# A change to a kernel

A Trainium2 kernel in raw Bass. Each change is traced through the code before it is run; then its result is given, and at the end why.

## The inputs

From the reference program:

~~~python
D_MODEL = 1024
BATCH = 1
SEQ = 512
DEPTH = 2
HEAD_DIM = 64
SB_HEADS = 4
MLA_HEADS = 4
RWKV_HEADS = 8
SB_WIDTH = SB_HEADS * HEAD_DIM
MLA_WIDTH = MLA_HEADS * HEAD_DIM
RWKV_WIDTH = RWKV_HEADS * HEAD_DIM
MIX_WIDTH = SB_WIDTH + MLA_WIDTH + RWKV_WIDTH
MLA_Q_LORA = 192
MLA_KV_LORA = 128
MLA_NOPE_DIM = 64
MLA_ROPE_DIM = 32
MLA_V_DIM = HEAD_DIM
ROPE_THETA = 10000.0
RWKV_DECAY_LORA = 64
RWKV_AAA_LORA = 64
RWKV_GATE_LORA = 128
RWKV_GN_EPS = 64e-5
SB_COLS = 3 * SB_WIDTH
MLA_COLS = MLA_Q_LORA + MLA_KV_LORA + MLA_ROPE_DIM
RWKV_COLS = 3 * RWKV_WIDTH + RWKV_DECAY_LORA + RWKV_AAA_LORA + RWKV_GATE_LORA
IN_COLS = SB_COLS + MLA_COLS + RWKV_COLS
D_FF = 2816
CONV_WIDTH = 3
Q_BLOCK = 128
LN_EPS = 1e-5
RMS_EPS = 1e-6
DEEPNORM_ALPHA = (2 * DEPTH) ** 0.25
DEEPNORM_BETA = (8 * DEPTH) ** -0.25
N_MIXERS = 2
N_LAYERS_A = (DEPTH + N_MIXERS - 1) // N_MIXERS
N_LAYERS_B = DEPTH // N_MIXERS
LRU_WIDTH = D_MODEL
LRU_HEADS = 4
CONV_WIDTH_2 = 4
LRU_C = 8.0
def setup_inputs(seed=0):
    out = dict(first_inputs(seed))
    for name, value in second_inputs(seed + 1).items():
        if name != "x":
            out[name + "_2"] = value
    return out
def setup_inputs(seed=0):
    import zlib
    import numpy as np
    out = dict(_drawn_inputs(seed))
    spreads = {}
    factors = {'mla_q_norm': 8.0,
     'mla_kv_norm': 8.0,
     'rwkv_w2': 8.0,
     'rwkv_a0': 7.211,
     'rwkv_k_k': 5.611,
     'rwkv_k_a': 4.78,
     'rwkv_gn_g': 8.0,
     'rwkv_gn_b': 8.0,
     'ffn_conv_b': 8.0,
     'norm_mix_g_2': 3.414,
     'lru_b_y_2': 8.0,
     'lru_b_in_2': 5.911,
     'lru_conv_b_2': 5.516,
     'lru_b_a_2': 8.0,
     'lru_b_x_2': 8.0,
     'lru_b_out_2': 22.199,
     'norm_ffn_g_2': 3.641,
     'pool_scale_2': 4.137}
    for name, (base, spread) in spreads.items():
        noise = np.random.default_rng([zlib.crc32(name.encode()), seed]).standard_normal(out[name].shape)
        drawn = base * np.exp(spread * noise) if base else spread * noise
        out[name] = __import__('jax').numpy.asarray(drawn.astype(out[name].dtype))
    for name, factor in factors.items():
        out[name] = (out[name] * factor).astype(out[name].dtype)
    return out
~~~

## The kernel

This version passes the check below. Parts that the changes do not touch are left out, as marked.

~~~python
from contextlib import ExitStack, contextmanager
import numpy as np
import concourse.bass as bass
from concourse import mybir
F32 = mybir.dt.float32
F32R = mybir.dt.float32r
I32 = mybir.dt.int32
ALU = mybir.AluOpType
ACT = mybir.ActivationFunctionType
AX_X = mybir.AxisListType.X
P = 128
S = 512
D = 1024
KT = D // P
# ... lines 15 to 32 left out
C_WO = 26
C_FFN = []
_s = C_WO + KT
# ... lines 36 to 40 left out
C_Y, C_IN, C_AX, C_OUT, C_F0 = 0, 8, 16, 20, 28
# ... lines 42 to 49 left out
class Place:
    def __init__(self, pair0, use0, special):
        self.pair0, self.use0, self.special = pair0, use0, special
    def chunk(self, s, i=0):
        return self.pair0 * 2 + s + i * 2
    def landed(self, s, i=0):
        return (self.pair0 + s // 2 + i + 1) * 16
    def use(self, s, i=0):
# ... lines 58 to 110 left out
class Chain:
# ... lines 112 to 116 left out
        wait = self.apart or type(self.eng).wait_ge
        wait(self.eng, self.sem, self.base + self.n)
    @contextmanager
    def loop(self, count, calls):
        base, n = self.base, self.n
        with self.eng.Fori(0, count) as i:
# ... lines 123 to 126 left out
def build(nc, x_in, stream, mod_stream, vecs1, vecs2, consts, out):
    ctx = ExitStack()
    with ctx:
# ... lines 130 to 159 left out
        norm_sum = at("norm_sum", [P, S], krv_at)
        norm_sq = at("norm_sq", [P, S], krv_at + 2048)
        sq = at("sq", [P, 2, S], krv_at + 4096)
# ... lines 163 to 250 left out
        dbank = [ctx.enter_context(nc.psum_tensor(f"dense{i}", [P, S], F32)) for i in range(2)]
        aux = [ctx.enter_context(nc.psum_tensor(f"aux{i}", [P, S], F32)) for i in range(6)]
# ... lines 253 to 268 left out
        pe_chunk = sem("pe_chunk")
# ... lines 270 to 275 left out
        dve_chain, act_chain, pool_chain = sem("dve_chain"), sem("act_chain"), sem("pool_chain")
        sq_ready, sums_tile, sums_pe = sem("sq_ready"), sem("sums_tile"), sem("sums_pe")
        var_ready, sd_ready, stat_ready, rows_pe = (sem("var_ready"), sem("sd_ready"),
                                                    sem("stat_ready"), sem("rows_pe"))
        n_mul, n_aff = sem("n_mul"), sem("n_aff")
# ... lines 281 to 341 left out
        def _(sp):
# ... lines 343 to 360 left out
            first = C_FFN[0][0]
            with sp.Fori(0, DEPTH) as layer:
                n0 = layer * LC + 2
                with sp.Fori(0, first // 2) as i:
# ... lines 365 to 367 left out
                with sp.Fori(0, MODS) as i:
                    for j in range(2):
                        load(n0 + first + i * 2 + j, j)
# ... lines 371 to 373 left out
                with sp.Fori(0, (LC - first) // 2 - MODS) as i:
                    for j in range(2):
                        load(n0 + first + 2 * MODS + i * 2 + j, j)
            with sp.Fori(0, LC2 // 2 - 1) as i:
# ... lines 378 to 384 left out
        def _(pe):
            def split_product(o, w, w_rows, k_rhs, first, last):
# ... lines 387 to 389 left out
                pe.matmul(o, a, h, start=first, stop=False)
                pe.matmul(o, a, l, start=False, stop=False)
                return pe.matmul(o, b, h, start=False, stop=last)
            def dense(pl, s, i, h, l, tiles=KT, tile_sem=None, tile_at=0, part=None):
                slot = s % 2
                pe.wait_ge(lo_done, pl.chunk(s, i) + 1)
# ... lines 396 to 401 left out
                if k == tiles - 1:
                    m.then_inc(pe_chunk, 1)
            def section(pl, s, count, h, l, tiles=KT, tile_sem=None, tile_at=0, extra=None,
                        late=None, part=None):
                for j in range(2):
                    dense(pl, s + j, 0, h, l, tiles, tile_sem if j == 0 else None, tile_at, part)
                    if late:
                        late(j)
                if count > 2:
                    with pe.Fori(1, count // 2) as i:
                        for j in range(2):
                            dense(pl, s + j, i, h, l, tiles)
                            if extra:
# ... lines 415 to 426 stand in the diff
                    for t in range(BLOCKS):
                        m = pe.matmul(aux[4 + n][:, t * P:(t + 1) * P],
                                      stat[:, 2 + n, t:t + 1].to_broadcast([P, P]),
                                      const("ident"), start=True, stop=True)
                m.then_inc(rows_pe, 1)
            def latent(L, pl):
                pe.wait_ge(in_landed, 32)
                pe.wait_ge(csq_ready, L + 1)
                pe.matmul(aux[0][:], const("ones"), csq[:, 0, :], start=True, stop=False)
                pe.matmul(aux[0][:], const("ones", slice(0, 64)), csq[0:64, 1, :],
                          start=False, stop=True)
                pe.matmul(aux[1][:], const("ones"), csq[:, 2, :], start=True, stop=True)\
                  .then_inc(c_ms, 1)
# ... lines 440 to 444 left out
                pe.wait_ge(lo_done, pl.chunk(C_UP + 1) + 1)
# ... lines 446 to 468 left out
                m.then_inc(pe_chunk, 2)
            def attention(L, pl):
# ... lines 471 to 508 left out
                def lora(n):
                    if n == 0:
                        pe.wait_ge(lo_done, pl.chunk(C_LORA) + 1)
                        pe.wait_ge(ll_ready, L * 2 + 2)
                    if n < 2:
                        pe.wait_ge(bank_free[n], pl.use(C_WO + n))
# ... lines 515 to 519 left out
                    split_product(dbank[n % 2][:], (slot, col), r, (xh[r, t, :], xl[r, t, :]),
                                  True, True).then_inc(lora_pe if n < 11 else pe_chunk, 1)
# ... lines 522 to 556 left out
            def recurrence_block(B, b, half):
# ... lines 558 to 561 left out
                for n, src in enumerate((Bh, K, V)):
                    for p in range(4):
                        m = pe.transpose(aux[n][:, p * P:(p + 1) * P], src[:, p, :],
# ... lines 565 to 608 left out
                for h in range(8):
                    pe.matmul(aux[0][:, h * 64:(h + 1) * 64], nT[:, 4 * (h % 2) + h // 2, :],
                              tV[:, h * 64:(h + 1) * 64], start=(h == 0), stop=False,
                              skip_group_check=True)
                for c in range(2):
# ... lines 614 to 616 left out
                    for p in range(4):
                        m = pe.matmul(aux[0][rows, p * P:(p + 1) * P], A[:, p, rows],
                                      s_in[:, p, :], start=False, stop=(p == 3),
                                      skip_group_check=True)
                    m.then_inc(u0_pe, 1)
                    for p in range(4):
                        cols = slice(p * P, (p + 1) * P)
                        pe.matmul(aux[2][:, cols], tK[rows, cols], tV[rows, cols],
                                  start=(p == 0), stop=False, skip_group_check=True)
# ... lines 626 to 633 left out
                    for p in range(4):
                        cols = slice(p * P, (p + 1) * P)
                        m = pe.matmul(aux[2][:, cols], tB[rows, cols], uu[rows, cols],
                                      start=False, stop=(p == 3), skip_group_check=True)
                    m.then_inc(s_pe, 1)
                for p in range(4):
# ... lines 640 to 642 left out
                    pe.matmul(o, uu[:, cols], lbT[:, p:p + 5:4, :], start=(p % 2 == 0),
                              stop=False, skip_group_check=True)
                    pe.matmul(o, tV[:, cols], lkT[:, p:p + 5:4, :], start=False, stop=False,
                              skip_group_check=True)
                    for c in range(2):
                        t = slice(64 * c, 64 * c + 64)
                        m = pe.matmul(o[:, :, t], st[:, (2 * half + c) % 4, p, :],
                                      R_now[:, p, t].unsqueeze(1).to_broadcast([P, 2, 64]),
                                      start=False, stop=(p % 2 == 1 and c == 1),
                                      skip_group_check=True)
                    if p % 2:
                        m.then_inc(y_pe, 1)
            def group_norm(L, pl):
                for q in range(2):
# ... lines 657 to 661 left out
                    dense(pl, C_WO + q, 0, xh, xl, part=range(4))
# ... lines 663 to 668 left out
            with pe.Fori(0, DEPTH) as L:
# ... lines 670 to 675 left out
                with pe.Fori(0, 2) as i:
# ... lines 677 to 679 left out
                section(pl, C_WO, KT, xh, xl, tile_sem=mixl_ready, tile_at=L * 8,
# ... lines 681 to 690 left out
                for g, tiles in enumerate(GROUPS1):
                    up, down = C_FFN[g]
# ... lines 693 to 695 left out
                    late = section(pl, down, KT, hidh, hidl, tiles, tile_sem=hidl_ready,
# ... lines 697 to 703 left out
            for h in range(4):
                pe.wait_ge(lo_done, pl.chunk(C_AX + h) + 1)
# ... lines 706 to 713 left out
                m.then_inc(pe_chunk, 1)
            section(pl, C_OUT, KT, xh, xl, tile_sem=xl_ready, tile_at=48)
            norm_sums(5, 6)
            H1 = H0 + 8
            def ffn2(c0, xl_at, hid_at):
                section(pl, c0, 8, xh, xl, tile_sem=xl_ready, tile_at=xl_at)
                section(pl, c0 + 8, 8, hidh, hidl, tile_sem=hidl_ready, tile_at=hid_at)
                with pe.Fori(1, GROUPS2) as g:
                    pg = Place(pl.pair0 + g * 8, [pl.use0[0] + g * 8, pl.use0[1] + g * 8],
                               pl.special)
                    with pe.Fori(0, 4) as i:
                        for j in range(2):
                            dense(pg, c0 + j, i, xh, xl)
                    for j in range(2):
                        dense(pg, c0 + 8 + j, 0, hidh, hidl, 8,
                              hidl_ready if j == 0 else None, hid_at + g * 8)
                    with pe.Fori(1, 4) as i:
                        for j in range(2):
                            dense(pg, c0 + 8 + j, i, hidh, hidl)
            ffn2(C_F0, 56, H1)
            norm_sums(6, 7)
            for c in range(2):
                pe.wait_ge(lo_done, pl.chunk(C_POOL + c) + 1)
# ... lines 737 to 744 left out
                m.then_inc(pe_chunk, 1)
            norm_sums(7, 8)
            ffn2(C_F1, 72, H1 + 32)
            norm_sums(8, 9)
        @block.scalar
        def _(act):
            chain = Chain(act, act_chain)
            def prepare(pl, s, i=0, lead=False):
                slot = s % 2
                act.wait_ge(w_landed[slot], pl.landed(s, i))
                if not lead:
                    act.wait_ge(pe_chunk, pl.chunk(s, i) - 1)
                act.activation(wh[:, slot].rearrange("p k m -> p (k m)"), raw[:, slot, :],
                               ACT.Copy).then_inc(hi_done, 1)
            def done(pl, s, i=0, more=True):
                if more:
# ... lines 761 to 770 stand in the diff
            def split_hi(dst, src):
                act.activation(dst, src, ACT.Copy).then_inc(xh_ready, 1)
            def layer_norm(k, g, b, then=None):
                norm_stats(k)
                for m in range(KT):
                    act.wait_ge(n_mul, 8 * k + m + 1)
                    act.activation(x[:, m, :], nt[:, m % 2, :], ACT.Identity,
                                   scale=vec(g, m), bias=vec(b, m)).then_inc(n_aff, 1)
# ... lines 779 to 787 stand in the diff
                if m in (0, 3):
                    prepare(place1(0), m % 2, 0, True)
            act.wait_ge(in_landed, 32)
            act.activation(cond[:], pv2[:, V2["c"]:V2["c"] + 8], ACT.Sigmoid)\
               .then_inc(cond_sig, 1)
            lam = pv2[:, V2["lam"]:V2["lam"] + 8]
            chain(act.activation(small[:, 0, :], lam, ACT.Abs))
            chain(act.activation(small[:, 0, :], small[:, 0, :], ACT.Exp, scale=-1.0))
            act.activation(small[:, 1, :], small[:, 0, :], ACT.Ln, bias=1.0).then_inc(lam_a, 1)
            def projections(L, pl):
                act.wait_ge(vecs_ready, L + 1)
                def keep_own(s, i, dst, col):
                    done(pl, s, i)
                    act.activation(dst, dbank[s % 2][:], ACT.Copy,
                                   scale=one_minus[:, bass.ds(col, 1)]).then_inc(shift_a, 1)
                for j in range(2):
                    keep_own(C_WAG + j, 0, wag[:, j, :], j)
                with act.Fori(0, 6) as i:
# ... lines 806 to 812 stand in the diff
                    done(pl, s)
                    act.activation(dst, dbank[s % 2][:], ACT.Copy)\
                       .then_inc(bank_free[s % 2], 1)
            def latent(L, pl):
                for s in (C_UP - 1, C_UP - 2):
                    act.wait_ge(bank_free[s % 2], pl.use(s) + 1)
                act.activation(csq[:, 0, :], cq[:, 0, :], ACT.Square)
                act.activation(csq[0:64, 1, :], cq[0:64, 1, :], ACT.Square)
                act.activation(csq[:, 2, :], ckv[:], ACT.Square).then_inc(csq_ready, 1)
                act.wait_ge(c_var, L + 1)
                act.activation(crs[:], crs[:], ACT.Ln).then_inc(c_sd, 1)
                act.wait_ge(c_sd, L * 2 + 1)
                act.activation(crs[:], crs[:], ACT.Exp, scale=-0.5).then_inc(c_sd, 1)
                act.wait_ge(vtok_pe, L + 1)
# ... lines 827 to 829 left out
                for n, (dst, src) in enumerate(((xh[:, 4, :], cq[:, 0, :]),
# ... lines 831 to 833 left out
                    act.activation(dst, src, ACT.Copy).then_inc(ch_ready, 1)
# ... lines 835 to 842 left out
                for s in (C_UP, C_UP + 1):
                    done(pl, s)
# ... lines 845 to 847 left out
            def attention(L, pl):
# ... lines 849 to 881 left out
                def lora_out(n):
                    p, src = n // 3, dbank[n % 2][:]
                    if n < 11:
                        act.wait_ge(lora_pe, L * 11 + n + 1)
                    else:
                        act.wait_ge(pe_chunk, pl.chunk(C_LORA) + 1)
                    if n % 3 == 0:
                        if p >= 2:
                            act.wait_ge(cum_ready, L * 4 + p - 1)
                        a = act.activation(decay[:, p % 2, :], src, ACT.Sigmoid,
                                           bias=vec("w0", p))
                    elif n % 3 == 1:
                        a = act.activation(aa[:, p, :], src, ACT.Sigmoid, bias=vec("a0", p))
                    else:
                        a = act.activation(gg[:, p, :], src, ACT.Copy)
                    a.then_inc(lora_read, 1)
                weights(0)
                for u in range(NU):
# ... lines 900 to 910 left out
                    if u == LORA_AT[-1] + 2:
                        done(pl, C_LORA)
# ... lines 913 to 926 left out
            def recurrence_block(B, b, last):
# ... lines 928 to 938 left out
                if not last:
# ... lines 940 to 944 left out
                if not last:
                    stage_block(b + 1, "A")
                for q in range(2):
                    act.wait_ge(y_pe, B * 2 + q + 1)
                    for g in range(2):
                        r = slice(64 * g, 64 * g + 64)
                        src = aux[3 + q][r, :].rearrange("q (p g t) -> q p g t", p=2, g=2)
                        a = act.activation(yy[r, 2 * q:2 * q + 2, bass.ts(b, P)],
                                           src[:, :, g, :], ACT.Copy)
                    a.then_inc(y_read, 1)
            def group_norm(L):
                for q in range(2):
                    for r in range(2):
                        k = L * 4 + 2 * q + r + 1
                        act.wait_ge(yc_ready, k)
                        act.activation(ysq[:, r, :], yc[:, r, :], ACT.Square)\
# ... lines 961 to 982 left out
            with act.Fori(0, DEPTH) as L:
                pl = place1(L)
                projections(L, pl)
                latent(L, pl)
                attention(L, pl)
                recurrence_inputs(L, pl)
                act.wait_ge(khat_ready, L + 1)
                act.wait_ge(rhat_ready, L + 1)
                stage_block(0, "KRV", False)
                act.wait_ge(bhat_ready, L + 1)
                stage_block(0, "B")
                act.wait_ge(hats_ready, L + 1)
                stage_block(0, "A")
                with act.Fori(0, BLOCKS - 1) as b:
# ... lines 997 to 1006 stand in the diff
                    with act.Fori(0, tiles) as i:
                        t = L * 22 + 8 * g + i
                        done(pl, up, i)
                        act.wait_ge(ua_zero, L + 1)
                        act.wait_ge(conv_done, t)
                        act.activation(ua[:, 2:S + 2], dbank[0][:], ACT.Copy)\
                           .then_inc(bank_free[0], 1)
                        act.wait_ge(conv_done, t + 1)
                        act.activation(gel[:], cv[:], ACT.Gelu, bias=vec("conv_b", 8 * g + i))\
# ... lines 1016 to 1026 stand in the diff
            act.wait_ge(n_aff, 32)
            def modulated(k, scale, bias, hi=True):
                act.wait_ge(fold_ready, 1)
                norm_stats(k)
                for m in range(KT):
                    act.wait_ge(n_mul, 8 * k + m + 1)
                    act.activation(nt[:, m % 2, :], nt[:, m % 2, :], ACT.Identity,
                                   scale=scale(m), bias=bias(m)).then_inc(n_aff, 1)
                    if hi:
                        act.wait_ge(n_aff, 8 * k + m + 1)
                        split_hi(xh[:, m, :], nt[:, m % 2, :])
            modulated(4, lambda m: small[:, 4, m:m + 1], lambda m: mod[:, 0, m:m + 1])
            with act.Fori(0, 4) as i:
                for j in range(2):
                    m = i * 2 + j
                    done(pl, C_Y + j, i)
                    act.activation(gate[:, m, :], dbank[j][:], ACT.Gelu_apprx_tanh,
                                   bias=vec2("b_y", m)).then_inc(bank_free[j], 1)
            with act.Fori(0, 4) as i:
                for j in range(2):
                    m = i * 2 + j
                    done(pl, C_IN + j, i)
# ... lines 1049 to 1054 left out
            def gates(h):
                done(pl, C_AX + h)
# ... lines 1057 to 1074 left out
                for t in range(2):
                    act.wait_ge(a_ready, 2 * h + t + 1)
                    act.wait_ge(m2_ready, 2 * h)
                    act.activation(nt[:, t, :], ga[:, o + t, :], ACT.Square)\
                       .then_inc(a2_ready, 1)
            def roots(h):
                o = 2 * (h % 2)
                for t in range(2):
                    act.wait_ge(m2_ready, 2 * h + t + 1)
                    act.activation(tb[o + t], tb[o + t], ACT.Sqrt).then_inc(m_ready, 1)
                for t in range(2):
                    act.wait_ge(h_ready, 2 * h + t + 1)
                    split_hi(xh[:, 2 * h + t, :], xc[:, 2 * h + t, :])
            gates(0)
            for h in range(1, 4):
                gates(h)
                roots(h - 1)
            roots(3)
            def gated_add(s, i, m, j, scale, bias, k):
# ... lines 1094 to 1107 stand in the diff
                def group(pg, h0, stats, end):
                    with act.Fori(0, 4) as i:
                        for j in range(2):
                            done(pg, c0 + j, i)
                            t = h0 + i * 2 + j
                            act.wait_ge(hf_ready, t)
                            act.activation(gel[:], dbank[j][:], ACT.Relu)\
                               .then_inc(bank_free[j], 1)
                            hidden_hi(hf_ready, t + 1, i * 2 + j, j)
                    def down(i, more):
# ... lines 1118 to 1127 stand in the diff
                g = GROUPS2 - 1
                group(Place(pl.pair0 + g * 8, [u + g * 8 for u in pl.use0], pl.special),
                      hid0 + g * 8, True, last)
            ffn2(C_F0, 5, 0, 0, False)
            norm_stats(6)
            def modulate(m):
                act.wait_ge(n_mul, 8 * 6 + m + 1)
                act.activation(nt[:, m % 2, :], nt[:, m % 2, :], ACT.Identity,
                               scale=small[:, 9, m:m + 1], bias=mod[:, 1, m:m + 1])\
                   .then_inc(n_aff, 1)
            modulate(0)
            for m in range(KT):
                if m + 1 < KT:
                    modulate(m + 1)
                act.wait_ge(pooled_ready, m + 1)
                split_hi(xh[:, m, :], hp[:, m % 2, :])
            for c in range(2):
                done(pl, C_POOL + c)
                for o in range(4):
                    m = 4 * c + o
                    if m >= 2:
                        act.wait_ge(y_add, 8 + m - 1)
# ... lines 1150 to 1157 stand in the diff
                act.wait_ge(n_mul, 8 * 8 + m + 1)
                act.activation(x[:, m, :], nt[:, m % 2, :], ACT.Copy,
                               scale=vec2("final_g", m)).then_inc(out_tile, 1)
        @block.vector
        def _(dve):
            chain = Chain(dve, dve_chain)
            tt, stt, ts = dve.tensor_tensor, dve.scalar_tensor_tensor, dve.tensor_scalar
            MUL, ADD, SUB = ALU.mult, ALU.add, ALU.subtract
            def prepare(n, slot):
                dve.wait_ge(hi_done, n + 1)
                tt(wl[:, slot].rearrange("p k m -> p (k m)"), raw[:, slot, :],
                   wh[:, slot].rearrange("p k m -> p (k m)").bitcast(F32), SUB)\
                    .then_inc(lo_done, 1)
            def done(pl, s, i=0, more=True):
                n = pl.chunk(s, i)
# ... lines 1173 to 1178 stand in the diff
                dve.wait_ge(sums_pe, k + 1)
                mean, ex2, var, inv = stat[:, 0, 0:4], stat[:, 0, 4:8], stat[:, 1, 0:4], \
                    stat[:, 2, 0:4]
                if centred:
                    chain(ts(stat[:, 0, :], aux[4][:, 0:8], 1.0 / D, None, MUL))
                    chain(stt(var, mean, -1.0, mean, MUL, MUL))
                    chain(tt(var, var, ex2, ADD))
                    ts(inv, var, 0.0, eps, ALU.max, ADD).then_inc(var_ready, 1)
                else:
                    ts(inv, aux[4][:, 4:8], 1.0 / D, eps, MUL, ADD).then_inc(var_ready, 1)
                dve.wait_ge(sd_ready, k + 1)
                if centred:
                    chain(dve.reciprocal(inv, inv))
                    stt(stat[:, 3, 0:4], mean, -1.0, inv, MUL, MUL).then_inc(stat_ready, 1)
# ... lines 1193 to 1195 left out
            def normal(m, centred):
                if centred:
                    chain(tt(nt[:, m % 2, :], x[:, m, :], aux[4][:], MUL))
                    tt(nt[:, m % 2, :], nt[:, m % 2, :], aux[5][:], ADD).then_inc(n_mul, 1)
                else:
                    tt(nt[:, m % 2, :], x[:, m, :], aux[4][:], MUL).then_inc(n_mul, 1)
            def norm_tiles(centred, xh_at, source):
                normal(0, centred)
                for m in range(KT):
                    if m + 1 < KT:
                        if m and not centred:
                            dve.wait_ge(xl_ready, xh_at + m)
                        normal(m + 1, centred)
                    dve.wait_ge(xh_ready, xh_at + m + 1)
                    low(xl[:, m, :], source(m), xh[:, m, :], xl_ready)
            for m in range(KT):
                dve.wait_ge(xh_ready, m + 1)
                low(xl[:, m, :], x[:, m, :], xh[:, m, :], xl_ready)
                if m in (0, 3):
                    prepare(m % 2, m % 2)
# ... lines 1216 to 1224 left out
            def projections(L, pl):
                dve.wait_ge(vecs_ready, L + 1)
                def add_previous(s, i, dst, col, k):
                    prepare(pl.chunk(s, i) + 2, s % 2)
# ... lines 1229 to 1234 left out
                with dve.Fori(0, 6) as i:
# ... lines 1236 to 1238 left out
                for s in range(C_SB, C_UP):
                    prepare(pl.chunk(s) + 2, s % 2)
# ... lines 1241 to 1244 left out
            def latent(L, pl):
# ... lines 1246 to 1259 left out
                for n, (r, t, src) in enumerate(((slice(0, P), 4, cq[:, 0, :]),
# ... lines 1261 to 1263 left out
                    low(xl[r, t, :], src, xh[r, t, :], cl_ready)
# ... lines 1265 to 1270 left out
                for s in (C_UP, C_UP + 1):
                    prepare(pl.chunk(s) + 2, s % 2)
            def attention(L, pl):
# ... lines 1274 to 1308 left out
                for u in range(NU):
# ... lines 1310 to 1328 left out
                    if u == LORA_AT[-1] + 3:
                        prepare(pl.chunk(C_LORA) + 2, C_LORA % 2)
# ... lines 1331 to 1350 left out
            def recurrence_block(B, half):
                def turn(dst, src, hs):
                    return dve.transpose(dst[:, hs, :].rearrange("p h t -> p (h t)"),
                                         src[:, hs, :].rearrange("p h t -> p (h t)"))
# ... lines 1355 to 1394 left out
            def group_norm(L):
                for q in range(2):
# ... lines 1397 to 1404 left out
                        dve.wait_ge(gv_pe, L * 4 + 2 * q + r + 1)
                        ts(ysq[:, r, :], aux[2 + r][:], 1.0 / HD, GN_EPS, MUL, ADD)\
                            .then_inc(gvar_ready, 1)
                    for r in range(2):
                        dve.wait_ge(gsd_ready, L * 6 + 3 * q + 3)
                        tt(yc[:, r, :], yc[:, r, :], ysq[:, r, :], MUL).then_inc(gn_mul, 1)
                    for r in range(2):
                        p = 2 * q + r
                        dve.wait_ge(gn_aff, L * 4 + p + 1)
                        chain(tt(yc[:, r, :], yc[:, r, :], bv[:, p, :], ADD))
                        tt(yc[:, r, :], yc[:, r, :], gg[:, p, :], MUL).then_inc(yf_ready, 1)
                    for r in range(2):
                        p = 2 * q + r
# ... lines 1418 to 1423 stand in the diff
                else:
                    tt(x[:, m, :], x[:, m, :], dbank[s % 2][:], ADD)\
                        .then_inc(bank_free[s % 2], 1)
            with chain.loop(DEPTH, PER["layer"]) as L:
                pl = place1(L)
                projections(L, pl)
                latent(L, pl)
                attention(L, pl)
                recurrence_inputs(L, pl)
                with dve.Fori(0, 2) as i:
                    for half in range(2):
                        recurrence_block(L * 4 + i * 2 + half, half)
# ... lines 1436 to 1443 stand in the diff
                    up, down = C_FFN[g]
                    def mod_times_cond(off, i, j):
                        if g == 2:
                            return
                        pairs = L * MODS + (g * MODS + off) // 2 + i
                        dve.wait_ge(mod_landed[j], (pairs + 1) * 16)
                        tt(mraw[:, j], mraw[:, j], cond[:].unsqueeze(2)
                           .to_broadcast([P, KT, P]), MUL).then_inc(mod_mul, 1)
                    with chain.loop(tiles, 2) as i:
                        t = L * 22 + 8 * g + i
                        mod_times_cond(0, i, 0)
                        done(pl, up, i)
                        dve.wait_ge(bank_free[0], pl.use(up, i) + 1)
                        dve.wait_ge(gel_ready, t)
                        m = i + 8 * g
                        chain(ts(cv[:], ua[:, 2:S + 2], vec("conv2", m), None, MUL))
                        chain(stt(cv[:], ua[:, 1:S + 1], vec("conv1", m), cv[:], MUL, ADD))
                        stt(cv[:], ua[:, 0:S], vec("conv0", m), cv[:], MUL, ADD)\
                            .then_inc(conv_done, 1)
                        mod_times_cond(0, i, 1)
                        done(pl, up + 1, i)
                        dve.wait_ge(gel_ready, t + 1)
                        tt(hf[:, 0, :], gel[:], dbank[1][:], MUL).then_inc(bank_free[1], 1)
                        dve.wait_ge(hidh_ready, t + 1)
                        low(hidl[:, i, :], hf[:, 0, :], hidh[:, i, :], hidl_ready)
# ... lines 1469 to 1476 stand in the diff
                norm_scale(L * 2 + 1, True, LN_EPS)
                norm_tiles(True, L * 16 + 16, lambda m: x[:, m, :])
            pl = PLACE2
            H0 = DEPTH * 22
            dve.wait_ge(mod_out, DEPTH)
            def fold(dst, l, at, gain):
                return stt(small[:, dst, :], mod[:, l, at:at + 8], 1.0, gain, ADD, MUL)
            def gain(name, l):
                return pv2[:, V2[name] + 8 * l:V2[name] + 8 * l + 8]
            fold(4, 0, 8, gain("mix_g", 0))
            fold(5, 0, 32, gain("ffn_g", 0))
            fold(9, 1, 8, gain("mix_g", 1))
            fold(10, 1, 32, gain("ffn_g", 1))
# ... lines 1490 to 1494 left out
            with dve.Fori(0, 4) as i:
                for j in range(2):
                    done(pl, C_Y + j, i)
            with chain.loop(4, 6) as i:
                for j in range(2):
                    m = i * 2 + j
                    done(pl, C_IN + j, i)
# ... lines 1502 to 1512 left out
            def one_minus_a2(h):
                done(pl, C_AX + h)
# ... lines 1515 to 1523 left out
                    dve.wait_ge(gx_ready, m + 1)
                    chain(tt(gx[:, o, :], gx[:, o, :], tb[o], MUL))
                    chain(dve.tensor_tensor_scan(xc[:, m, :], ga[:, o, :], gx[:, o, :], 0.0,
                                                 MUL, ADD))
                    tt(xc[:, m, :], xc[:, m, :], gate[:, m, :], MUL).then_inc(h_ready, 1)
                for t in range(2):
                    m = 2 * h + t
                    dve.wait_ge(xh_ready, 48 + m + 1)
                    low(xl[:, m, :], xc[:, m, :], xh[:, m, :], xl_ready)
            one_minus_a2(0)
            for h in range(1, 4):
                one_minus_a2(h)
                scan(h - 1)
            scan(3)
# ... lines 1538 to 1546 stand in the diff
                def group(pg, h0, end):
                    with dve.Fori(0, 4) as i:
                        for j in range(2):
                            t = h0 + i * 2 + j
                            done(pg, c0 + j, i)
                            dve.wait_ge(bank_free[j], pg.use(c0 + j, i) + 1)
                            tt(hf[:, j, :], gel[:], gel[:], MUL).then_inc(hf_ready, 1)
                            dve.wait_ge(hidh_ready, t + hidh0 + 1)
                            low(hidl[:, i * 2 + j, :], hf[:, j, :], hidh[:, i * 2 + j, :],
                                hidl_ready)
# ... lines 1557 to 1565 stand in the diff
                with dve.Fori(0, GROUPS2 - 1) as g:
                    group(Place(pl.pair0 + g * 8, [pl.use0[0] + g * 8, pl.use0[1] + g * 8],
                                pl.special), hid0 + g * 8, False)
                g = GROUPS2 - 1
                group(Place(pl.pair0 + g * 8, [u + g * 8 for u in pl.use0], pl.special),
                      hid0 + g * 8, last)
            ffn2(C_F0, 5, 0, 56, 0, H0 + 8, False)
            norm_scale(6, False, RMS_EPS)
            chain(dve.memset(cs[:, :, 0:16], 0.0))
            normal(0, False)
            def pooled(m):
                dve.wait_ge(window_ready, m + 1)
                stt(hp[:, m % 2, :], hp[:, m % 2, :], 1.0 / POOL_WINDOWS[m // 2],
                    nt[:, m % 2, :], MUL, SUB).then_inc(pooled_ready, 1)
# ... lines 1580 to 1595 left out
            for c in range(2):
                done(pl, C_POOL + c)
# ... lines 1598 to 1603 left out
            for m in range(KT):
                if m >= 2:
                    dve.wait_ge(out_tile, m - 1)
                normal(m, False)
        @block.gpsimd
        def _(pool):
            chain = Chain(pool, pool_chain, wait_apart)
            for n, s in enumerate((mod_red, mod_red, sums_tile, sums_tile)):
                pool.memset(small[:, 14, n:n + 1], 0.0).then_inc(s, 1)
            pool.wait_ge(in_landed, 32)
            def clear_sums(k, ready, value, centred=False):
                pool.wait_ge(sums_pe, k)
                wait_apart(pool, ready, value)
                if centred:
# ... lines 1618 to 1632 stand in the diff
                chain(pool.tensor_copy(pv[:], pv_next[:]))
                pool.tensor_scalar(one_minus[:, 0:14], pv[:, V1["mu"]:V1["mu"] + 14], -1.0, 1.0,
                                   ALU.mult, ALU.add)
                pool.tensor_scalar(one_minus[:, 14:18], pv[:, V1["k_a"]:V1["k_a"] + 4], -1.0, 1.0,
                                   ALU.mult, ALU.add).then_inc(vecs_ready, 1)
                wait_apart(pool, krot_ready, L + 1)
                for h in range(4):
                    t = pool.tensor_copy(kh[64:96, h, :], krot[64:96, :])
                t.then_inc(kh_rope, 1)
                pool.wait_ge(up_dve, L * 4 + 4)
                pool.wait_ge(up_act, L * 8 + 8)
                wait_apart(pool, kh_rope, L + 1)
                for p in range(4):
                    pool.tensor_scalar(kk[:, p, :], krv[:, p, :], vec("k_k", p), None, ALU.mult)
                pool.wait_ge(cum_ready, L * 4 + 4)
                wait_apart(pool, lora_read, L * 12 + 12)
                for p in range(4):
# ... lines 1650 to 1652 left out
                    chain(pool.tensor_scalar(b, aa[:, p, :], vec("k_a", p),
                                             one_minus[:, 14 + p:15 + p], ALU.mult, ALU.add))
# ... lines 1655 to 1682 left out
                with pool.Fori(1, BLOCKS) as b:
# ... lines 1684 to 1690 left out
                with chain.loop(MODS, 4) as i:
                    for j in range(2):
# ... lines 1693 to 1695 left out
                        chain(pool.tensor_tensor(w[:, 0:4], w[:, 0:4], w[:, 4:8], ALU.add))
                        chain(pool.tensor_tensor(w[:, 0:2], w[:, 0:2], w[:, 2:4], ALU.add))
                        pool.wait_ge(mod_pe, m)
                        pool.tensor_tensor(mred[:, j, :], w[:, 0], w[:, 1], ALU.add)\
# ... lines 1700 to 1702 left out
                clear_sums(L * 2 + 2, sums_pe, L * 2 + 2)
# ... lines 1704 to 1742 left out
def weight_stream(a):
    out = np.zeros((CHUNKS, P, CHUNK), np.float32)
    R0 = 768 + 352
    for l in range(DEPTH):
# ... lines 1747 to 1773 left out
        for m in range(KT):
            o[C_WO + m] = chunk_of(a["w_o"][l], slice(m * P, (m + 1) * P))
        up_w, down_w = a["ffn_w_up"][l], a["ffn_w_down"][l]
        for g, n in enumerate(GROUPS1):
            up, down = C_FFN[g]
# ... lines 1779 to 1782 left out
            for m in range(KT):
                o[down + m] = chunk_of(down_w, slice(m * P, (m + 1) * P), 8 * g * P, n)
    o = out[DEPTH * LC:]
    for m in range(KT):
# ... lines 1787 to 1789 left out
        o[C_OUT + m] = chunk_of(a["lru_w_out_2"][0], c)
    def square(w):
        return w.reshape(2, P, 2, P).transpose(1, 2, 0, 3).reshape(P, 512)
    for h in range(4):
        o[C_AX + h] = np.concatenate([square(a[n][0, h]) for n in ("lru_w_a_2", "lru_w_x_2")], 1)
    for c in range(2):
        o[C_POOL + c] = np.concatenate([square(a["pool_w_2"][0, 2 * c + g]) for g in range(2)], 1)
    for l, c0 in enumerate((C_F0, C_F1)):
        w1, w2 = a["ffn_w1_2"][l], a["ffn_w2_2"][l]
        for g in range(GROUPS2):
            for t in range(8):
                f = (8 * g + t) * P
                o[c0 + 16 * g + t] = chunk_of(w1, slice(f, f + P))
                o[c0 + 16 * g + 8 + t] = chunk_of(w2, slice(t * P, (t + 1) * P), 8 * g * P)
# ... lines 1804 to 1853 left out
~~~

## The check

Each version is built for the chip and then run in the instruction-level simulator with its race detector on. The run must end, and the outputs must be finite and agree with the reference within bounds. A version can fail by a data race, a semaphore race, a deadlock, NaN or inf, wrong values, a read of memory that it has not written, or a refusal by the build. The simulator fills memory that was never written with NaN and refuses most reads of bytes that still belong to an earlier tile.

## Change 1, to the kernel above

~~~diff
--- before.py
+++ after.py
@@ -415,12 +415,21 @@
                                 extra(i - 1, j)
                 return (lambda j: extra(count // 2 - 1, j)) if extra else None
             def norm_sums(k, s, centred=False):
-                pe.wait_ge(sums_tile, 8 * s + 10)
-                for n, src in ((0, norm_sum), (1, norm_sq))[0 if centred else 1:]:
+                parts = ((0, norm_sum[:], x[:, KT - 1, :]),
+                         (1, norm_sq[:], sq[:, 1, :]))[0 if centred else 1:]
+                def add(n, src, first, last):
                     for t in range(BLOCKS):
                         m = pe.matmul(aux[4][:, 4 * n + t:4 * n + t + 1],
                                       src[:, t * P:(t + 1) * P], const("ones", n=1),
-                                      start=True, stop=True)
+                                      start=first and t == 0, stop=last, skip_group_check=True)
+                    return m
+                pe.wait_ge(sums_tile, 7 * s + 9)
+                pe.wait_ge(n_mul, 8 * k)
+                for n, most, _ in parts:
+                    add(n, most, n == parts[0][0], False)
+                pe.wait_ge(sq_ready, 8 * s + 8)
+                for n, _, tail in parts:
+                    m = add(n, tail, False, True)
                 m.then_inc(sums_pe, 1)
                 pe.wait_ge(stat_ready, k + 1)
                 for n in range(2 if centred else 1):
@@ -761,10 +770,15 @@
                     prepare(pl, s + 2, i)
                 else:
                     act.wait_ge(pe_chunk, pl.chunk(s, i) + 1)
-            def squares(pl, k, s, m, i=0, j=0):
+            def square(k, m, summed):
+                if m == 1:
+                    act.wait_ge(sums_pe, summed)
+                else:
+                    act.wait_ge(sums_tile, 7 * k + max(m + 1, 2))
+                act.activation(sq[:, m % 2, :], x[:, m, :], ACT.Square).then_inc(sq_ready, 1)
+            def squares(pl, k, s, m, i, summed):
                 act.wait_ge(bank_free[s % 2], pl.use(s, i) + 1)
-                act.wait_ge(sums_tile, 8 * k + m + 1)
-                act.activation(sq[:, j, :], x[:, m, :], ACT.Square).then_inc(sq_ready, 1)
+                square(k, m, summed)
             def norm_stats(k):
                 act.wait_ge(var_ready, k + 1)
                 act.activation(stat[:, 2, 0:4], stat[:, 2, 0:4], ACT.Sqrt).then_inc(sd_ready, 1)
@@ -779,9 +793,7 @@
                     act.wait_ge(n_aff, 8 * k + m + 1)
                     split_hi(xh[:, m, :], x[:, m, :])
                     if then is not None:
-                        act.wait_ge(sums_tile, 8 * then + m + 1)
-                        act.activation(sq[:, m % 2, :], x[:, m, :], ACT.Square)\
-                           .then_inc(sq_ready, 1)
+                        square(then, m, k + 1)
             for m in range(KT):
                 act.wait_ge(x_landed[m // 2], 16)
                 split_hi(xh[:, m, :], x[:, m, :])
@@ -806,7 +818,7 @@
                     for j in range(2):
                         keep_own(C_KRV + j, i, krv[:, i * 2 + j, :], i * 2 + j + 2)
                 act.wait_ge(n_aff, L * 16)
-                act.wait_ge(sums_tile, L * 24 + 2)
+                act.wait_ge(sums_tile, L * 21 + 2)
                 for s, dst in zip(range(C_SB, C_UP), (sbq[:, 0, :], sbq[:, 1, :], sbk[:, 0, :],
                                                       sbk[:, 1, :], sbvT[:, 0, :], sbvT[:, 1, :],
                                                       cq[:, 0, :], cq[:, 1, :], ckv[:])):
@@ -997,10 +1009,10 @@
                     recurrence_block(L * 4 + b, b, False)
                 recurrence_block(L * 4 + BLOCKS - 1, BLOCKS - 1, True)
                 group_norm(L)
-                with act.Fori(0, KT // 2) as i:
+                for i in range(KT // 2):
                     for j in range(2):
                         done(pl, C_WO + j, i)
-                        squares(pl, L * 3, C_WO + j, i * 2 + j, i, j)
+                        squares(pl, L * 3, C_WO + j, i * 2 + j, i, L * 2)
                 layer_norm(L * 2, "ln1_g", "ln1_b")
                 for g, tiles in enumerate(GROUPS1):
                     up, down = C_FFN[g]
@@ -1016,11 +1028,11 @@
                            .then_inc(gel_ready, 1)
                         done(pl, up + 1, i)
                         hidden_hi(bank_free[1], pl.use(up + 1, i) + 1, i, 0)
-                    with act.Fori(0, KT // 2) as i:
+                    for i in range(KT // 2):
                         for j in range(2):
                             done(pl, down + j, i)
                             if g == 2:
-                                squares(pl, L * 3 + 1, down + j, i * 2 + j, i, j)
+                                squares(pl, L * 3 + 1, down + j, i * 2 + j, i, L * 2 + 1)
                 layer_norm(L * 2 + 1, "ln2_g", "ln2_b", L * 3 + 2)
             pl = PLACE2
             H0 = DEPTH * 22
@@ -1094,14 +1106,13 @@
                 done(pl, s, i)
                 act.activation(nt[:, j, :], dbank[j][:], ACT.Identity, scale=scale(m),
                                bias=bias(m)).then_inc(bank_free[j], 1)
-            with act.Fori(0, 4) as i:
+            for i in range(4):
                 for j in range(2):
                     m = i * 2 + j
                     gated_add(C_OUT + j, i, m, j, lambda m: mod[:, 0, bass.ds(16 + m, 1)],
                               lambda m: small[:, 8, bass.ds(m, 1)], 5)
                     act.wait_ge(y_add, m + 1)
-                    act.wait_ge(sums_tile, 8 * 6 + m + 1)
-                    act.activation(sq[:, j, :], x[:, m, :], ACT.Square).then_inc(sq_ready, 1)
+                    square(6, m, 5)
             def ffn2(c0, k, lay, hid0, last):
                 modulated(k, lambda m: small[:, 5 if lay == 0 else 10, m:m + 1],
                           lambda m: mod[:, lay, 24 + m:25 + m])
@@ -1118,10 +1129,10 @@
                         for j in range(2):
                             done(pg, c0 + 8 + j, i, more)
                             if stats:
-                                squares(pg, k + 2, c0 + 8 + j, i * 2 + j, i, j)
-                    with act.Fori(0, 3) as i:
-                        down(i, True)
-                    down(3, not end)
+                                squares(pg, k + 2, c0 + 8 + j, i * 2 + j, i,
+                                        k + 1)
+                    for i in range(4):
+                        down(i, not end or i < 3)
                 with act.Fori(0, GROUPS2 - 1) as g:
                     group(Place(pl.pair0 + g * 8, [pl.use0[0] + g * 8, pl.use0[1] + g * 8],
                                 pl.special), hid0 + g * 8, False, False)
@@ -1150,8 +1161,7 @@
                     act.activation(nt[:, o % 2, :], aux[o][:], ACT.Copy,
                                    scale=small[:, 11, m:m + 1]).then_inc(ax_read, 1)
                     act.wait_ge(y_add, 8 + m + 1)
-                    act.wait_ge(sums_tile, 8 * 8 + m + 1)
-                    act.activation(sq[:, o % 2, :], x[:, m, :], ACT.Square).then_inc(sq_ready, 1)
+                    square(8, m, 7)
             ffn2(C_F1, 7, 1, 32, True)
             norm_stats(8)
             for m in range(KT):
@@ -1173,6 +1183,9 @@
                 if more:
                     prepare(n + 2, s % 2)
                 dve.wait_ge(pe_chunk, n + 1)
+            def refill(pl, s, i=0, more=True):
+                if more:
+                    prepare(pl.chunk(s, i) + 2, s % 2)
             def low(dst, src, hi, ready):
                 tt(dst, src, hi.bitcast(F32), SUB).then_inc(ready, 1)
             def norm_scale(k, centred, eps):
@@ -1418,6 +1431,7 @@
                         dve.wait_ge(mixh_ready, L * 8 + 4 + p + 1)
                         low(xl[:, 4 + p, :], yc[:, r, :], xh[:, 4 + p, :], mixl_ready)
             def residual(pl, s, i, m, alpha):
+                dve.wait_ge(pe_chunk, pl.chunk(s, i) + 1)
                 if alpha:
                     stt(x[:, m, :], x[:, m, :], ALPHA, dbank[s % 2][:], MUL, ADD)\
                         .then_inc(bank_free[s % 2], 1)
@@ -1436,8 +1450,8 @@
                 group_norm(L)
                 with dve.Fori(0, 4) as i:
                     for j in range(2):
-                        done(pl, C_WO + j, i)
                         residual(pl, C_WO + j, i, i * 2 + j, True)
+                        refill(pl, C_WO + j, i)
                 norm_scale(L * 2, True, LN_EPS)
                 norm_tiles(True, L * 16 + 8, lambda m: x[:, m, :])
                 for g, tiles in enumerate(GROUPS1):
@@ -1469,8 +1483,8 @@
                     with dve.Fori(0, 4) as i:
                         for j in range(2):
                             mod_times_cond(16, i, j)
-                            done(pl, down + j, i)
                             residual(pl, down + j, i, i * 2 + j, g == 0)
+                            refill(pl, down + j, i)
                 dve.wait_ge(mod_pe, (L + 1) * 2 * MODS)
                 tt(mod[:, bass.ds(L, 1), :].rearrange("p l c -> p (l c)"), aux[0][:, 0:48],
                    pv2[:, bass.ds(V2["b_mod"] + L * 48, 48)], ADD).then_inc(mod_out, 1)
@@ -1538,9 +1552,9 @@
             with dve.Fori(0, 4) as i:
                 for j in range(2):
                     m = i * 2 + j
-                    done(pl, C_OUT + j, i)
                     dve.wait_ge(bank_free[j], pl.use(C_OUT + j, i) + 1)
                     tt(x[:, m, :], x[:, m, :], nt[:, j, :], ADD).then_inc(y_add, 1)
+                    refill(pl, C_OUT + j, i)
             def ffn2(c0, k, lay, xh_at, hid0, hidh0, last):
                 norm_scale(k, False, RMS_EPS)
                 norm_tiles(False, xh_at, lambda m: nt[:, m % 2, :])
@@ -1557,9 +1571,10 @@
                     def down(i, more):
                         for j in range(2):
                             m = i * 2 + j
-                            done(pg, c0 + 8 + j, i, more)
+                            dve.wait_ge(pe_chunk, pg.chunk(c0 + 8 + j, i) + 1)
                             stt(x[:, m, :], dbank[j][:], mod[:, lay, bass.ds(40 + m, 1)],
                                 x[:, m, :], MUL, ADD).then_inc(bank_free[j], 1)
+                            refill(pg, c0 + 8 + j, i, more)
                     with dve.Fori(0, 3) as i:
                         down(i, True)
                     down(3, not end)
@@ -1618,15 +1633,13 @@
                     pool.memset(norm_sum[:], 0.0)
                 chain(pool.memset(norm_sq[:], 0.0))
             def sum_tiles(s, centred=False):
-                with pool.Fori(0, 4) as i:
-                    for j in range(2):
-                        m = i * 2 + j
-                        pool.wait_ge(sq_ready, 8 * s + m + 1)
-                        pool.wait_ge(sums_tile, 8 * s + m + 2)
-                        if centred:
-                            pool.tensor_tensor(norm_sum[:], norm_sum[:], x[:, m, :], ALU.add)
-                        pool.tensor_tensor(norm_sq[:], norm_sq[:], sq[:, j, :], ALU.add)\
-                            .then_inc(sums_tile, 1)
+                for m in range(KT - 1):
+                    pool.wait_ge(sq_ready, 8 * s + m + 1)
+                    pool.wait_ge(sums_tile, 7 * s + m + 2)
+                    if centred:
+                        pool.tensor_tensor(norm_sum[:], norm_sum[:], x[:, m, :], ALU.add)
+                    pool.tensor_tensor(norm_sq[:], norm_sq[:], sq[:, m % 2, :], ALU.add)\
+                        .then_inc(sums_tile, 1)
             with chain.loop(DEPTH, PER["pool"]) as L:
                 pool.wait_ge(vecs_landed, 16 * (L + 1))
                 wait_apart(pool, n_aff, L * 16)
~~~

### Trace

1. Hunks in order.
- PE `norm_sums`: sums tiles 0..6 from `norm_sum`/`norm_sq`, then tile 7 from `x[:, 7]` and `sq[:, 1]`, accumulating in `aux[4]`; waits on `sums_tile`, `n_mul`, `sq_ready`.
- ACT `square`/`squares`: new waits on `sums_pe` and `sums_tile`, slot `m % 2`.
- `layer_norm`: calls `square(then, m, k + 1)`.
- `projections`: `L * 24 + 2` becomes `L * 21 + 2`.
- ACT loops for C_WO, down, C_OUT and the ffn2 down part become Python loops; the pooling tiles call `square(8, m, 7)`.
- DVE: `refill` added; `residual`, C_OUT and ffn2 `down` update `x` before refilling `wl`.
- Pool `sum_tiles`: seven unrolled tiles.

2. Does the count of `sums_tile` agree everywhere? Two memsets give 2. Each statistic adds 7. Before statistic s the value is 7s+2, and after it 7s+9. Pool tile 0 waits for 7s+2, tile 3 for 7s+5, tile 6 for 7s+8, each equal to the value left by its predecessor. PE waits for 7s+9. Three statistics per layer give 21, so `L * 21 + 2` is the value at a layer boundary. The counts agree.

3. Can ACT overwrite a square before its reader is done? Tile 0 of statistic k waits for 7k+2: every earlier Pool add is done, including tile 6 in slot 0. Tile 2 waits for 7k+3 (tile 0 added), tile 3 for 7k+4 (tile 1 added), and tile 7 for 7k+8 (tile 5 added). Slot 1 last held tile 7, which only PE reads; tile 1 waits for `sums_pe` instead. Pool's last read of slot 1 was tile 5, covered by tile 0's wait on the same ACT queue.

4. Are the `summed` values right? The pairs (norm, statistic) are 0:0, 1:1, 2:3, 3:4, 4:5, 5:6, 6:7, 7:8, 8:9. Statistic 2 is prepared in layer 0 and has no PE consumer in this numbering.
- s=0 waits 0, and s=1 waits `L*2+1` = 1, after norm 0.
- s=2 waits 2, after norm 1.
- s=3 waits 2; its predecessor's tile 7 has no PE reader, so nothing more is needed.
- s=4 waits 3, s=5 waits 4.
- s=6 waits 5 and s=8 waits 7. The two ffn2 calls have k=5 and k=7: s=7 waits 6 and s=9 waits 8.
Where PE reads the preceding tile 7, the wait names the norm that read it, and none names the norm currently being gathered, so it cannot block its own producer.

5. Does the accumulation in `aux[4]` hold? For a centred norm the first pass issues columns 0..3 then 4..7, with `start` only at column 0. The Trainium skill's PSUM page says that such a start clears the written bits over the whole bank on the quadrants written, and that a later matmul without it overwrites where the bit is clear and adds where it is set. Each output is 128 partitions by one column. Columns 1..7 therefore overwrite on the first pass, and all eight accumulate on the second. For the uncentred form `parts[0][0]` is 1, so column 4 starts the bank; DVE reads only `aux[4][:, 4:8]`. No stale column is read.

6. Could PE begin writing bank 4 while an older reader is active? The sums now begin before tile 7 is squared. DVE's `normal` reads `aux[4]`, and its `n_mul` comes on the multiplication or on the later addition. Eight per norm gives `8 * k` when all earlier norms have been applied, exactly PE's new wait. The recurrence's `aux[3 + q]` copies precede C_WO on ACT, and `sums_tile` 7s+9 requires ACT to have squared tile 6 after them. The row matmuls still wait for `stat_ready`, after DVE has read the column sums. The overlap is closed.

7. Who writes `x[:, 7]` and `sq[:, 1]` before PE reads them? `sq_ready` 8s+8 comes from square 7. In the residual cases ACT waits on `bank_free`, incremented by DVE's write of `x[:, 7]`; in C_OUT it waits for `y_add`. Thus PE has both data dependencies. The layer norm later rewrites `x` only after `n_mul`, which follows the rows, `stat_ready` and `sums_pe`. The Pool reads of `x[:, 0..6]` are covered as well, since PE's `sums_pe` follows 7s+9. `x` and `sq` are matmul operands in SBUF with the same [128, 128] slice as the old sums; the left-out declaration of `x` shows no dtype, but `low` subtracts it against float32 views.

8. Is `sq` safe where it shares space with `krv`? `norm_sum`, `norm_sq` and the two `sq` slots occupy offsets 0, 2048, 4096 and 6144 from `krv_at`. After statistic 2, slot 1 has just been written by ACT, and Pool no longer consumes its tile 7. ACT itself makes the next `krv` writes through `keep_own`, after later preparations and PE chunks; DVE's additions belong behind `shift_a`. The Trainium skill says that the ScalarE queue is strict FIFO. The preparations after that square also feed `hi_done`, `lo_done` and `pe_chunk`, which the later `krv` chunk waits for. Pool's remaining reads and its `vecs_ready` keep their order.

9. Does moving DVE's refill lose the bank or weight wait? Take chunk n. `residual` now waits for `pe_chunk` n+1 before reading `dbank`. Then `prepare(n + 2)` waits for `hi_done` n+3. ACT produces that only after its `done` waited for `pe_chunk` n+1, so PE has left the old weight slot. C_OUT reads `nt`, not the bank; its `bank_free` wait follows ACT's bank read. ffn2 adds an explicit `pe_chunk` wait before reading `dbank`. No weight overwrite precedes its read.

10. Can the new order cycle? ACT issues its high-half preparation in `done` before waiting on DVE's residual. DVE can write the residual and free the bank without that preparation, then refill. ACT squares, Pool adds, and PE proceeds to the norm after its chunks. For the final group `not end or i < 3` gives true at i=0,1,2 and false at i=3, matching DVE's `down(3, not end)`. Earlier groups always refill. No cycle appears.

11. Are the changed indices buildable? `max(m + 1, 2)` needs a Python integer. The WO, FFN-down, C_OUT and ffn2 callers now use `range`; `layer_norm` and pooling already do. In the changed lines, runtime `L` appears only in semaphore expressions or places. `bass.ds` with an integer is also used as `ts`-style slicing arithmetic, and the unrolled widths are unchanged.

12. Forecast: no fault follows from the printed lines. The riskiest access is PE's direct read of `sq[:, 1, :]`; `pe.wait_ge(sq_ready, 8 * s + 8)` closes its production and `act.wait_ge(sums_pe, summed)` closes its reuse. The remaining doubt lies in left-out aliases and declarations. The version should pass.

Verdict before the run: it passes the check (chance of passing: 82 in 100).

### Result

The version passed the check. It also gave the right result on a Trainium2 chip.

## Why change 1 passed

A near version failed with a data race:

~~~text
PsumBankConflict: PSUM bank conflict (core 0): PE WRITE(aux4) and the earlier DVE READ(aux4) both use PSUM bank 6, partitions 0-31, and nothing orders them: the earlier instruction is DVE instruction #1373 and engine PE is only synchronized with DVE instructions through #1371.
Prior Instruction I-9010 : DVE TensorTensor out=[dt.float32@nt_68_set+512:[[1024, 128], [1, 512]]] in=[dt.float32@x_49_set+3584:[[4096, 128], [1, 512]], dt.float32@aux4_set:[[512, 128], [1, 512]]] op=AluOpType.mult  update:S[dve_chain]++1
[cut]
~~~

From that version to this one:

~~~diff
--- before.py
+++ after.py
@@ -425,4 +425,5 @@
                     return m
                 pe.wait_ge(sums_tile, 7 * s + 9)
+                pe.wait_ge(n_mul, 8 * k)
                 for n, most, _ in parts:
                     add(n, most, n == parts[0][0], False)
~~~

It could break most easily at the statistic gathered inside `layer_norm(L * 2 + 1, "ln2_g", "ln2_b", L * 3 + 2)`. There ACT squares tile m once that tile is normalized, while DVE is still normalizing later tiles from `aux[4]`. Formerly PE waited for `8 * s + 10`, hence for all eight squares, and tile 7's square needed norm 3's last `n_mul`. The new `7 * s + 9` needs only tiles 0 to 6.

`pe.wait_ge(n_mul, 8 * k)` restores the order. Norm 4 uses statistic 5, so PE waits for 32, which norm 3 reaches with its tile 7.

The near version lacked only this line. Its message shows a DVE multiplication of `x_49_set+3584` (3584 / 512 = tile 7) by `aux4_set` into slot 1 of `nt`, updating `dve_chain`: the centred `normal(7)`, likely of norm 3. In `norm_tiles`, tile 6's addition, `low` of tile 5 and tile 7's multiplication follow each other, which fits PE being ordered through #1371 and the read being #1373.

The rule is the message's: a PE write and a DVE read in one bank and partitions must be ordered. The Trainium skill's PSUM page agrees, by bank and quadrant. In the residual, C_OUT and pooling cases DVE's update of an earlier `x` tile already follows the previous norm's reads.

The trace in hindsight. The forecast was right. Step 6 decided it: it asked whether PE could enter `aux[4]` under an older DVE read and closed that with `8 * k`. It did not single out statistic 5, the one place where the removed eighth-tile wait had protected the bank. Step 12 then ranked `sq[:, 1, :]` as riskiest, though the near run broke on `aux[4]`. Step 7 covers the residual and C_OUT writers of `x[:, 7]` but omits `layer_norm`, where `n_aff` before the square closes it, and pooling, where `y_add` does.

Step 8 rests on left-out lines for DVE's additions and Pool's remaining reads; step 11's remark on `bass.ds` is a guess. The pass settles these for the checker, and the chip run gave the right result. The message also prints `x` as float32. One label in step 6 is wrong: it calls `aux[4]` bank 4, while the message places `aux4` in PSUM bank 6. The reasoning does not depend on that number.

To carry over. When a wait on the last of several producers is shortened so that PE starts early, check what else the dropped wait ordered, here DVE's reads of the same PSUM bank from the previous norm, and count the replacement wait at the statistic gathered while that norm still runs.
